# A change to a kernel

A Trainium2 kernel in raw Bass. Each change is traced through the code before it is run; then its result is given, and at the end why.

## The inputs

From the reference program:

~~~python
D_MODEL = 1024
BATCH = 1
SEQ = 512
DEPTH = 1
N_MEM = 256
GRID_W = 64
HY_W = 512
NA_HEADS = 8
NA_HEAD_DIM = 64
NA_W = NA_HEADS * NA_HEAD_DIM
NA_WIN_ROWS = 8
NA_WIN_COLS = 16
SC_W = 512
XA_HEADS = 4
XA_HEAD_DIM = D_MODEL // XA_HEADS
D_FF = 2816
HY_ORDER = 2
HY_EMB = 33
HY_HIDDEN = 64
HY_FAST_DECAY = 0.3
HY_SLOW_DECAY = 1.5
HY_TARGET = 1e-2
N_BRANCH = 3
EPS = 1e-6
PROJ_W = 3 * HY_W + 3 * NA_W + 3 * SC_W + N_BRANCH * D_MODEL
N_META = 16
BLK = 128
META_BLK = BLK
MLA_HEADS = 6
MLA_Q_RANK = 256
MLA_KV_RANK = 128
MLA_NOPE = 64
MLA_ROPE = 32
MLA_V = 64
ROPE_THETA = 10000.0
DIFF_HEADS = 4
DIFF_QK = 32
DIFF_V = 2 * DIFF_QK
SWA_HEADS = 6
SWA_KV_HEADS = 2
SWA_HD = 64
WINDOW = 128
REL_BUCKETS = 32
REL_MAX_DIST = 128
N_BIAS_HEADS = DIFF_HEADS + SWA_HEADS
D_FF_2 = -(-(8 * D_MODEL) // (3 * 256)) * 256
NEG_INF = -1e30
D_IN = sum(IN_WIDTHS)
IN_OFFSETS = tuple(sum(IN_WIDTHS[:i + 1]) for i in range(len(IN_WIDTHS) - 1))
_drawn_inputs = setup_inputs
def setup_inputs(seed=0):
    out = dict(first_inputs(seed))
    for name, value in second_inputs(seed + 1).items():
        if name != "x":
            out[name + "_2"] = value
    return out
def setup_inputs(seed=0):
    import zlib
    import numpy as np
    out = dict(_drawn_inputs(seed))
    spreads = {}
    factors = {'gate_bias': 8.0,
     'hy_b1': 8.0,
     'hy_b2': 8.0,
     'hy_freq': 8.0,
     'na_rpb': 8.0,
     'attn_norm_2': 8.0,
     'mla_q_norm_2': 8.0,
     'mla_kv_norm_2': 8.0,
     'diff_lambda_2': 64.0,
     'diff_subln_2': 45.752,
     'swa_sinks_2': 8.0,
     'ffn_norm_2': 6.951,
     'final_norm_2': 8.103}
    for name, (base, spread) in spreads.items():
        noise = np.random.default_rng([zlib.crc32(name.encode()), seed]).standard_normal(out[name].shape)
        drawn = base * np.exp(spread * noise) if base else spread * noise
        out[name] = __import__('jax').numpy.asarray(drawn.astype(out[name].dtype))
    for name, factor in factors.items():
        out[name] = (out[name] * factor).astype(out[name].dtype)
    return out
~~~

## The kernel

This version passes the check below. Parts that the changes do not touch are left out, as marked.

~~~python
import math
from itertools import islice
import numpy as np
import concourse.bass as bass
from concourse import mybir
F32 = mybir.dt.float32
F32R = mybir.dt.float32r
ALU = mybir.AluOpType
ACT = mybir.ActivationFunctionType
AX = mybir.AxisListType
L = 512
LK = 528
D = 1024
# ... lines 14 to 44 left out
        self.hi, self.lo = hi, lo
# ... lines 46 to 55 left out
    def says(self, *what, by=1):
        self.n += by
        for w in what:
            if w is not None:
                self.when[w] = (self, self.n)
        return self.sem, by
# ... lines 62 to 66 left out
    def wait_ge(self, *what):
        for w in what:
            if w is None or self.counting:
                continue
            sig, n = self.when[w]
            if n > self.had.get(id(sig), 0):
                self.had[id(sig)] = n
                self.e.wait_ge(sig.sem, n)
class Ring:
    def __init__(self, place, items, first=None):
        self.place, self.items, self.n = place, list(items), 0
        self.had = dict.fromkeys(items, first)
    def take(self, name):
        i = self.items[self.n % len(self.items)]
        self.n += 1
        old, self.had[i], self.place[name] = self.had[i], ("gone", name), i
        return i, old
# ... lines 84 to 104 left out
    free, end, orders = dict.fromkeys(todo, 0.0), {}, {e: [] for e in todo}
# ... lines 106 to 116 left out
        at, _, e, task = best
        todo[e].remove(task)
        orders[e].append(task[1])
        free[e] = end[e, task[1]] = at + task[2]
    return orders
def program(nc, A, out, park):
    when, place, order, last_of = {}, {}, [], {}
# ... lines 124 to 130 left out
    def sb(name, shape, dt=F32, at=None):
        size = 4 * math.prod(shape[1:])
        size = -(-size // 32) * 32
        off = top[0] if at is None else at
# ... lines 135 to 137 left out
    def pair(name, shape, at=None):
# ... lines 139 to 151 left out
    ident = sb("ident", [128, 128])
    ones = sb("ones", [128, 128])
# ... lines 154 to 159 left out
    rstd = sb("rstd", [128, LK])
    rh_at = top[0]
    rh = sb("rh", [128, LK])
    rts = sb("rt", [128, 8])
    sums_at = top[0]
    sums = sb("sums", [128, 2, L])
    acc, eighth = sums[:, 0, :], sums[:, 1, :]
# ... lines 167 to 170 left out
    T = [sb(f"tmp{i}", [128, LK])[:] for i in range(6)]
    small = sb("small", [128, 64])
    EPS_AP, LAM = small[:, 0:1], small[:, 1:2]
# ... lines 174 to 195 left out
    G1 = Area(shared).pair("G1", [128, 22, L])
# ... lines 197 to 240 left out
    ratio, spread = y01[:, 0, :], y01[:, 1, :].rearrange("p (a b) -> p a b", a=4)
# ... lines 242 to 246 left out
    ps = nc.alloc_psum_tensor("ps", [128, 8, 512], F32)
    psf = ps[:].rearrange("p a b -> p (a b)")
    def P(name, i=0, n=1):
        return par[:, PCOL[name] + i:PCOL[name] + i + n]
# ... lines 251 to 255 left out
    products = signal("pe_products")
    zf_in, w12_in, dec_in, meta_in = (signal(f"{n}_landed") for n in ("zf", "w12", "dec", "meta"))
    squared = signal("act_squares")
    added_pool, added_dve = signal("pool_square_sums"), signal("dve_square_sums")
    roots, scales = signal("act_roots"), signal("dve_scales")
    h_hi, h_lo = signal("act_h_hi"), signal("dve_h_lo")
    act_part, dve_part, pool_part = signal("act_steps"), signal("dve_steps"), signal("pool_steps")
    act_out, dve_out = signal("act_evacuated"), signal("dve_evacuated")
    bank_had, bank_at = {}, {}
    def bank(name, ring):
        i = ring.items[ring.n % len(ring.items)]
        ring.n += 1
        old, bank_had[i], bank_at[name] = bank_had.get(i), name, i
        if old is not None:
            pe.wait_ge(("free", old))
        return ps[:, i, :]
    def out_of(name):
        return ps[:, bank_at.get(name, 0), :]
# ... lines 274 to 295 left out
            dve.e.tensor_tensor(w.lo, raw[n % NRAW][:], w.hi, ALU.subtract).then_inc(*lo_made.says(("lo", n)))
# ... lines 297 to 324 left out
        def next(self):
            if self.n % 8 == 0:
                self.c = chunk_pe(self.name)
            b = self.n % 8
            self.n += 1
            return ws(self.c)[:, b * 128:(b + 1) * 128]
        def says(self):
            return [over(self.c)] if self.n % 8 == 0 or self.n == self.total else []
# ... lines 333 to 335 left out
        def next(self, k=1):
            for _ in range(k):
                if self.n % 8 == 0:
                    self.chunk()
                self.n += 1
    def mm(o, a, b, start, stop):
        pe.e.matmul(o, a.hi, b.hi, start=start, stop=False, skip_group_check=True)
        pe.e.matmul(o, a.hi, b.lo, start=False, stop=False, skip_group_check=True)
        return pe.e.matmul(o, a.lo, b.hi, start=False, stop=stop, skip_group_check=True)
    def mm32(o, a, b, start=True, stop=True):
        return pe.e.matmul(o, a, b, start=start, stop=stop, skip_group_check=True)
    def tile(o, blocks, nk, rhs, name, ready=None, beside=lambda k: None):
# ... lines 348 to 357 left out
        at = 0
# ... lines 359 to 363 left out
    def square(v, m, src, W, prev, last=False, slots=None):
        if m == 0:
            if prev is not None:
                act.wait_ge(("sum", prev))
            act.e.activation(acc[:, 0:W], src, ACT.Square).then_inc(*squared.says(("sq", v, 0)))
        elif last and m == 7:
            if prev is not None:
                act.wait_ge(("sum", prev))
            act.e.activation(eighth[:, 0:W], src, ACT.Square).then_inc(*squared.says(("sq", v, 7)))
        else:
            i, old = slots.take(("sq", v, m))
            act.wait_ge(old)
            act.e.activation(T[i][:, 0:W], src, ACT.Square).then_inc(*squared.says(("sq", v, m)))
    def load_roots():
        act.e.activation(small[:, 8:9], EPS_AP, ACT.Sqrt)
    def add_square(line, sig, v, m, W):
        line.wait_ge(("sq", v, m), ("added", v, m - 1) if m > 1 else ("sq", v, 0))
        line.e.tensor_tensor(acc[:, 0:W], acc[:, 0:W], T[place.get(("sq", v, m), 0)][:, 0:W], ALU.add).then_inc(
            *sig.says(("added", v, m), ("gone", ("sq", v, m))))
    def total(v, W, o, n, last, mat=None):
        mat = ones[:] if mat is None else mat
        pe.wait_ge(("added", v, n - 1 - last) if n - 1 - last > 0 else ("sq", v, 0))
        i = mm32(o[:, 0:W], mat, acc[:, 0:W], True, not last)
        if last:
            pe.wait_ge(("sq", v, n - 1))
            i = mm32(o[:, 0:W], mat, eighth[:, 0:W], False, True)
        i.then_inc(*products.says(("sum", v), ("done", ("sum", v))))
    def root(v, W, n, o):
        act.wait_ge(("sum", v))
        act.e.activation(o, out_of(("sum", v))[:, 0:W], ACT.Sqrt, scale=1.0 / n, bias=EPS_AP).then_inc(
            *roots.says(("root", v), ("free", ("sum", v))))
    def inverse(v, o):
        dve.wait_ge(("root", v))
        dve.e.reciprocal(o, o).then_inc(*scales.says(("scale", v)))
    def total_of_tokens(v, o, of=4, part=0):
        ats = [128 * (of * part + j) for j in range(of)]
        pe.wait_ge(("added", key(v), added_tiles(v)))
        for j, at in enumerate(ats):
            mm32(o[:, j:j + 1], acc[:, at:at + 128], ones[:, 0:1], j == 0, False)
        for m in range(added_tiles(v) + 1, 7):
            pe.wait_ge(("sq", v, m))
            for j, at in enumerate(ats):
                mm32(o[:, j:j + 1], T[place.get(("sq", v, m), 0)][:, at:at + 128], ones[:, 0:1], False, False)
# ... lines 407 to 413 stand in the diff
        return v if isinstance(v, str) else v[0]
    def rt(v):
        at = 4 if key(v)[0] == "n" else 0
        return rts[:, at:at + 4] if isinstance(v, str) else rts[:, at + 2 * v[1]:at + 2 * v[1] + 2]
    def root_of_tokens(v, n):
        act.wait_ge(("sum", v))
        act.e.activation(rt(v), out_of(("sum", v))[:, 0:rt(v).shape[1]], ACT.Sqrt, scale=1.0 / n, bias=EPS_AP).then_inc(
            *roots.says(("root", v), ("free", ("sum", v))))
    def inverse_of_tokens(v):
        dve.wait_ge(("root", v))
        dve.e.reciprocal(rt(v), rt(v)).then_inc(*scales.says(("token scale", v)))
    def spread_tokens(v, o):
        pe.wait_ge(("token scale", v))
        n = rt(v).shape[1]
        for j in range(n):
            i = mm32(o[:, 128 * j:128 * j + 128], rt(v)[:, j:j + 1].broadcast_to([128, 128]), ident[:], j == 0, j == n - 1)
        i.then_inc(*products.says(("done", ("spread", v))))
    def scale_of_tokens(v, o):
        act.wait_ge(("done", ("spread", v)))
        act.e.activation(o, out_of(("spread", v)), ACT.Copy).then_inc(*act_out.says(("scale", v), ("free", ("spread", v))))
    def first_three(blocks, products_of, between=lambda: None):
# ... lines 435 to 455 left out
    rings = {}
# ... lines 457 to 474 left out
    def h_part(v, m, gain, dst, ready, freed):
        act.wait_ge(ready, freed)
        act.e.activation(dst.hi, x[:, m, :], ACT.Copy, scale=P(gain, m)).then_inc(*h_hi.says(("h hi", v, m)))
    def h_rest(v, m, gain, dst):
        dve.wait_ge(("h hi", v, m))
        dve.e.scalar_tensor_tensor(dst.lo, x[:, m, :], P(gain, m), dst.hi, ALU.mult, ALU.subtract).then_inc(
# ... lines 481 to 491 left out
    S_, D_ = KY[:, 0:4, :], KY[:, 4:8, :]
# ... lines 493 to 501 left out
    def hyena_pe():
        main = Ring(place, range(8))
        blocks, vblocks = Blocks("w_hy", 96), Blocks("w_nav", 32)
        pe.wait_ge("zf", "w12")
        mm32(bank("f1", main)[0:64], w12[0:33, 0:64], zf).then_inc(*products.says(("done", "f1")))
        def hy(m):
            tile(bank(("hy", m), main), blocks, 8, hk, ("hy", m), lambda k: ("h", "n0", k))
            if m == 1:
                o = bank("f2", main)
                pe.wait_ge(("sin", 1))
                mm32(o, w12[:, 64:192], hh[0:64, 1, :]).then_inc(*products.says(("done", "f2")))
# ... lines 513 to 520 left out
        def s(o, tt, i):
# ... lines 522 to 526 left out
            mm(b, (HS, HD)[i][:, tt * 128:(tt + 1) * 128], ws(n)[:, o * 512:(o + 1) * 512], True, True).then_inc(
# ... lines 528 to 593 left out
        lo, hi = ("Z", o, q, 0), ("Z", o, q, 1)
        return ("U", o, q, 0), ("F",) + hi, ("F",) + lo, ("G",) + lo
    def hyena_act():
# ... lines 597 to 610 left out
        def begun(t):
            if t == ("hy", 1):
# ... lines 613 to 616 left out
                act.e.activation(HD.hi, hh[:, 2, :], ACT.Copy, scale=P("sign")).then_inc(*act_part.says(("H hi", 1)))
# ... lines 618 to 621 left out
            if t == ("hy", 4):
                act.wait_ge("meta", ("sum", "n0"))
                act.e.activation(meta_sq, meta.rearrange("p a b -> p (a b)"), ACT.Square).then_inc(
# ... lines 625 to 629 left out
        def first(t):
            if t[0] == "hy":
                m = t[1]
                act.wait_ge(("scaled", t), "mt" if m == 11 else None)
                act.e.activation(vx(m), t_slot(t)[:, 0:L], ACT.Copy, scale=P("hy_short", 12 + m)).then_inc(
# ... lines 635 to 662 left out
    def hyena_dve():
        dve.e.memset(EPS_AP, EPS).then_inc(*dve_part.says("eps"))
# ... lines 665 to 676 left out
        def begun(t):
            if t == ("hy", 1):
# ... lines 679 to 684 left out
                dve.e.scalar_tensor_tensor(HD.lo, hh[:, 2, :], P("sign"), HD.hi, ALU.mult, ALU.subtract).then_inc(
# ... lines 686 to 702 left out
        def first(t):
            if t[0] == "hy":
                m = t[1]
                i, old = passing.take(t)
# ... lines 707 to 709 left out
            elif t[0] == "s":
                _, o, tt, i = t
                s, old = kept.take(t)
# ... lines 713 to 769 left out
        def second(t):
# ... lines 771 to 774 left out
            elif t[0] == "s":
                _, o, tt, i = t
                dst = (S_, D_)[i][:, tt, :]
# ... lines 778 to 781 left out
    def sine(b, n, i, bias, freq, slots):
# ... lines 783 to 788 left out
        s, old = slots.take(("turns", i))
# ... lines 790 to 809 left out
    def hyena_pool():
# ... lines 811 to 820 left out
        for o in range(2):
            for q in range(2):
                u = ("U", o, q)
                for up in range(2):
                    t = ("Z", o, q, up)
                    for i, (name, op) in enumerate((("F", ALU.subtract), ("G", ALU.add))):
                        s, old = ring.take((name,) + t)
# ... lines 828 to 833 left out
                s, old = ring.take(u + (0,))
# ... lines 835 to 870 left out
    def na_order(part, copies_first=False):
# ... lines 872 to 1018 left out
    def na_dve():
        qblocks, sblocks = Follow(chunk_dve), Follow(chunk_dve)
        kept, passing = Ring(place, range(4), ("done", ("y", 1, 1))), rings["passing"]
        def scaled(t, ring):
            i, old = ring.take(t)
# ... lines 1024 to 1026 left out
                dve.e.tensor_tensor(u, out_of(t), rh[:, 0:L], ALU.mult).then_inc(*dve_out.says(("free", t), ("scaled", t)))
# ... lines 1028 to 1069 left out
                dve.e.tensor_tensor_reduce(naP(t, a), out_of(("S", t, a))[:, 0:256], nab[hd % 4][:, o:o + 256], -1.0, 3e38,
                                           ALU.add, ALU.min, stat(t, 0)[:, a:a + 1]).then_inc(
                    *dve_out.says(("free", ("S", t, a)), ("neg", t, a)))
# ... lines 1073 to 1087 left out
    def na_pool():
        def bias(hd):
# ... lines 1090 to 1103 left out
            pool.e.tensor_tensor(g, g, xi, ALU.mult).then_inc(*pool_part.says(("sc y", m), ("gone", ("sc", m, 1))))
# ... lines 1105 to 1109 left out
        nothing = lambda t: None
# ... lines 1111 to 1129 left out
    early, late = slice(0, 256), slice(256, 512)
# ... lines 1131 to 1157 left out
    def merge_pe():
        main, blocks = rings["main"], Blocks("w_merge", 288)
# ... lines 1160 to 1177 left out
        seven = [main.items[(main.n + i) % 7] for i in range(7)]
        ring_p, ring_r, ring_q, ring_b = (Ring(place, seven[a:b]) for a, b in ((0, 1), (1, 2), (2, 4), (4, 7)))
        first = fence["gates"] = used["pe"]
# ... lines 1181 to 1223 left out
    def merge_act():
        blocks = Follow(chunk_act)
# ... lines 1226 to 1250 left out
        for i in range(4):
            act.wait_ge(("mem", i // 2), ("sum", "meta"), ("gone", ("qk", 3, 1)), ("yb", 3))
            act.e.activation(MEM_SQUARES[i], (mgh, mgl)[i // 2][:, 6 + i % 2, :], ACT.Square).then_inc(
# ... lines 1254 to 1307 left out
    def merge_dve():
        blocks = Follow(chunk_dve)
        scale = rh[:, 0:L]
# ... lines 1311 to 1324 left out
        def added(s, j):
            if s % 3:
                o = gate_sum(tile_of(s, j))
                dve.wait_ge(("gated", s, j), ("added in", s - 1, j) if s % 3 == 2 else ("gated", s - 1, j))
# ... lines 1329 to 1364 left out
        def c21(s):
            u = gate_slot(s, 1)
            dve.wait_ge(("done", ("gates A22", s)), ("m1", ("gates", s)))
            dve.e.tensor_tensor(u[:, early], gm1_of(s), out_of(("gQ", s))[:, 0:256], ALU.subtract).then_inc(
# ... lines 1369 to 1397 left out
        for i in range(8):
            dve.wait_ge(("scale", "mem"))
            dve.e.scalar_tensor_tensor(me(i), me(i), P("mem_norm", i), rstd[:, 0:256], ALU.mult, ALU.mult).then_inc(
# ... lines 1401 to 1414 left out
        for s in GATED:
# ... lines 1416 to 1430 left out
            dve.e.tensor_tensor(u[:, early], out_of(("gP", s))[:, 0:256], scale[:, early], ALU.mult).then_inc(
# ... lines 1432 to 1474 left out
    def merge_pool():
# ... lines 1476 to 1487 left out
        for i in range(1, 4):
            pool.wait_ge(("sq", "mem", 0), ("sq", "mem", i), ("added", "mem", i - 1) if i > 1 else None)
            pool.e.tensor_tensor(acc, acc, MEM_SQUARES[i], ALU.add).then_inc(*added_pool.says(("added", "mem", i)))
# ... lines 1491 to 1501 left out
    def gates_sp():
        def row_sum_in(s, *ready):
            sp.wait_ge(*ready)
            sp.e.dma_start(row_sum_of(s), A["w_merge"][3 * s][:, 0:512]).then_inc(
                *s1_in[(s - 3) % 2].says(("s1 in", ("gates", s)), by=16))
        def chunk_in(s, i):
            n = chunk_of(s, i)
            sp.wait_ge(raw_after.get(n, ("lo", n - NRAW)))
            sp.e.dma_start(raw[n % NRAW][:], A["w_merge"][3 * s - 1 + i]).then_inc(*raw_in[n % NRAW].says(("raw", n), by=16))
        row_sum_in(3, ("done", ("over", 3)))
        for s in GATED:
            chunk_in(s, 0)
            chunk_in(s, 1)
            if s < LATE:
                row_sum_in(s + 1, ("S4 lo", ("gates", s - 1)) if s > 3 else ("me", 7))
# ... lines 1517 to 1528 stand in the diff
        square(v, m, out_of((v, m)), L, prev, True, rings["act T"])
        if m < taken_off(v):
            act.wait_ge(Y01_FREE[v])
# ... lines 1532 to 1555 stand in the diff
                dve.wait_ge(("rs", v, 0))
                dve.e.tensor_tensor(x[:, 0, :], x[:, 0, :], T[i][:, 0:L], ALU.add).then_inc(
                    *dve_part.says(("x", v, 0), ("gone", ("rs", v, 0))))
            else:
                dve.wait_ge(("scale", v), old, ("off", v, m) if off else None)
# ... lines 1561 to 1568 stand in the diff
        h_rest(nv, 6, ngain, dst(6))
        h_rest(nv, 7, ngain, dst(7))
    def taken_off(v):
        return 6 if v == "r1" else 2
    def off_bank(m):
        return y01[:, m, :] if m < 2 else xaP[m // 2 - 1][:].rearrange("p a b -> p (a b)")[:, 512 * (m % 2):512 * (m % 2) + 512]
    def residual_pool(v, nv, again):
        for m in range(1, 8):
            pool.wait_ge(("rs", v, m), ("x", "again", m) if again else None)
            pool.e.tensor_tensor(x[:, m, :], x[:, m, :], t_slot(("rs", v, m))[:, 0:L], ALU.add).then_inc(
                *pool_part.says(("x", v, m), ("gone", ("rs", v, m))))
        squares_pool(nv)
    def squares_pool(v):
        for m in range(1, added_tiles(v) + 1):
            add_square(pool, added_pool, v, m, L)
    H_FREE = {"n2": ("done", ("gates A22", 11)), "n4": ("done", ("xq", 7)), "n6": "up 1", "n8": "w_out_2"}
    Y01_FREE = {"r1": ("mn", 7), "r3": ("off done", "r1"), "r5": ("off done", "r3")}
# ... lines 1586 to 1589 left out
    xaT = [[Pair(*(sb(f"xaT{z}{kc}{i}", [128, L], F32R, at)[:] for i, at in enumerate(xaT_at[z][kc]))) for kc in range(2)]
# ... lines 1591 to 1641 left out
        main = rings["main"]
# ... lines 1643 to 1667 left out
                tile(bank(("r1", m), main), oblocks, 8, lambda k: mg[:, k, :], ("r1", m), lambda k: ("mg", k))
# ... lines 1669 to 1677 left out
        blocks = Blocks("xa_wq", 64)
# ... lines 1679 to 1685 left out
        tile(bank(("xq", 3), xq_banks), blocks, 8, hk, ("xq", 3), lambda k: ("h", "n2", k))
# ... lines 1687 to 1728 left out
    def query_hi(m):
        act.wait_ge(("scaled", ("xq", m)))
        act.e.activation(XQ[:, m, :].hi, t_slot(("xq", m))[:, 0:L], ACT.Copy, scale=1.0 / 16).then_inc(
            *act_part.says(("q hi", m)))
    def xa_act():
# ... lines 1734 to 1752 left out
        def exponential(hd, j):
            s = xast[:, hd % 2, :]
            act.wait_ge(("xneg", hd, j), ("xa turned", hd - 2) if hd > 1 else None)
            act.e.activation(xaP[hd % 2][:, j, :], out_of(("xS", hd, j))[:, 0:256], ACT.Exp, bias=s[:, 4 + j:5 + j],
                             accum_out=s[:, 8 + j:9 + j]).then_inc(*act_out.says(("xP", hd, j), ("free", ("xS", hd, j))))
# ... lines 1758 to 1782 left out
    def query_scaled(m):
        i, old = rings["dve T"].take(("xq", m))
        dve.wait_ge(("done", ("xq", m)), ("scale", "n2"), old)
        dve.e.tensor_tensor(T[i][:, 0:L], out_of(("xq", m)), rh[:, 0:L], ALU.mult).then_inc(
            *dve_out.says(("free", ("xq", m)), ("scaled", ("xq", m))))
    def query_lo(m):
        dve.wait_ge(("q hi", m))
        dve.e.scalar_tensor_tensor(XQ[:, m, :].lo, t_slot(("xq", m))[:, 0:L], 1.0 / 16, XQ[:, m, :].hi, ALU.mult,
                                   ALU.subtract).then_inc(*dve_part.says(("q", m), ("gone", ("xq", m))))
    def xa_dve():
# ... lines 1793 to 1819 left out
        def divided(hd, j):
            s, P = xast[:, hd % 2, :], xaP[hd % 2][:, j, :]
# ... lines 1822 to 1824 left out
            dve.e.tensor_scalar(P, P, s[:, 12 + j:13 + j], None, ALU.mult).then_inc(*dve_part.says(("xa over", hd, j)))
# ... lines 1826 to 1835 left out
        for what, *of in XA_BY["DVE"]:
            if what == "chunk":
                chunk_dve()
            elif what == "scaled":
                query_scaled(*of)
            elif what == "lo":
                query_lo(*of)
            elif what == "v lo":
                value_lo(1, *of)
            elif what == "max":
                largest(*of)
            elif what == "over":
                divided(*of)
            elif what == "t lo":
                turned_lo(*of)
            else:
                output_lo(*of)
        f = Follow(chunk_dve)
        for m in range(8):
            f.next(8)
    def xa_pool():
        squares_pool("r1")
        residual_pool("r1", "n2", True)
        squares_pool("r3")
    def up_pe(v, name):
# ... lines 1861 to 1867 stand in the diff
        for i in range(1, 22):
            for j in range(1 if i == 1 else 0, 2):
                tile(bank((v, i, j), main), blocks, 8, hk, (v, i, j), lambda k: ("h", v, k))
                if (i, j) == (1, 1):
                    total_of_tokens(v, bank(("sum", v), rings["seven"]))
                elif (i, j) == (2, 1):
                    spread_tokens(v, bank(("spread", v), rings["seven"]))
    UP_CHUNKS = [8, 16, 16] + [16] * 18 + [8, 0]
    UP_LATE = [[] if i < 2 else [0, 1] if i == 2 else [i - 1] for i in range(23)]
    def ffn1_pe():
        residual_pe("r3")
# ... lines 1879 to 1888 stand in the diff
    def ffn1_act():
        f = Follow(chunk_act)
        residual_act("r3", "n4", "ng4", hm, lambda: f.next(8))
        kept = Ring(place, range(4), ("sum", "n4"))
        def finish(i):
            act.wait_ge(("glu", i))
            act.e.activation(G1[:, i, :].hi, t_slot(("u", i, 0))[:, 0:L], ACT.Copy).then_inc(*act_part.says(("G1 hi", i)))
        down = Follow(chunk_act)
        for n in range(23):
            f.next(UP_CHUNKS[n])
            if n == 22:
                down.next(8)
            if n == 2:
                root_of_tokens("n4", D)
                scale_of_tokens("n4", rh[:, 0:L])
            for i in UP_LATE[n]:
                f.next(8 if i == 1 else 0)
                for j in range(2):
                    s, old = kept.take(("u", i, j))
                    act.wait_ge(("scaled", ("n4", i, j)), old, ("gone", ("rs", "r3", 7)))
                    act.e.activation(T[s][:, 0:L], t_slot(("n4", i, j))[:, 0:L], ACT.Copy,
                                     scale=P("ffn_conv", 44 + j * 22 + i)).then_inc(*act_part.says(("middle", ("u", i, j))))
# ... lines 1911 to 1919 left out
        act.wait_ge(("done", ("n4", 21, 1)))
        for a in (0, 1):
            part = (h.hi, h.lo)[a]
            act.wait_ge("mt")
            act.e.activation(part[:, :, 0:16], part[:, :, L:LK], ACT.Copy).then_inc(*act_part.says(("h meta", a), "up 1"))
# ... lines 1925 to 1928 left out
    def ffn1_dve():
# ... lines 1930 to 1932 left out
        def finish(i):
            d = G1[:, i, :]
            dve.wait_ge(("G1 hi", i))
# ... lines 1936 to 1938 left out
        for n in range(23):
# ... lines 1940 to 1944 left out
            for i in UP_LATE[n]:
                f.next(8 if i == 1 else 0)
                for j in range(2):
                    t = ("n4", i, j)
                    s, old = passing.take(t)
                    dve.wait_ge(("done", t), ("scale", "n4"), old)
                    u = T[s][:, 0:L]
                    dve.e.tensor_tensor(u, out_of(t), rh[:, 0:L], ALU.mult).then_inc(
# ... lines 1953 to 1963 left out
    def ffn1_pool():
        residual_pool("r3", "n4", False)
        for i in range(22):
            u, v = t_slot(("u", i, 0))[:, 0:L], t_slot(("u", i, 1))[:, 0:L]
            pool.wait_ge(("gelu", i), ("uv", i, 1))
            pool.e.tensor_tensor(u, u, v, ALU.mult).then_inc(*pool_part.says(("glu", i), ("gone", ("u", i, 1))))
        squares_pool("r5")
    def out2_pe():
        main, blocks = rings["main"], Blocks("w_out_w", 32)
# ... lines 1973 to 2053 left out
    early, late = slice(0, 256), slice(256, 512)
    def ffn2_pe():
        main, blocks = rings["main"], Blocks("ffn_up_2", 16 * CLASSIC)
        first = [("n8", 0, 0), ("n8", 0, 1), ("n8", 1, 0)]
# ... lines 2058 to 2066 left out
        blocks = down_pe(last_x4)
        w_last = []
        for part in range(2):
# ... lines 2070 to 2082 left out
    DOWN_B = []
    for b in range(2):
        (a, z), (c, y) = DOWN_FIRST[b], DOWN_SECOND[b]
        first = G2f[:, a:z, :]
# ... lines 2087 to 2115 left out
    def down_pe(last_x4):
        main = rings["main"]
        def classic(blocks, parts, beside=lambda n: None):
# ... lines 2119 to 2138 left out
        def units(b):
            first = fence["down", b] = used["pe"]
# ... lines 2141 to 2168 left out
        blocks = Blocks("w_down", 24)
# ... lines 2170 to 2173 left out
        main = rings["main"]
# ... lines 2175 to 2254 left out
        for part in range(2):
# ... lines 2256 to 2381 left out
    def ffn2_dve():
        f = rings["f"]
        kept = Ring(place, range(4), ("added", "n8", 6))
        def evacuate(i, js=range(2)):
            for j in js:
                t = ("n8", i, j)
                s, old = kept.take(t)
# ... lines 2389 to 2437 left out
        for part in range(2):
# ... lines 2439 to 2487 left out
    def less_both(b, i):
        of, less = (5, DOWN_B[b][0]) if i == 2 else (2, DOWN_B[b][2])
# ... lines 2490 to 2618 left out
    def fast_dve(behind_w):
        def c22(p):
            dve.wait_ge(("done", ("M7", p)), ("w", p), ("gone", ("n8", p - 2, 1)))
            dve.e.tensor_tensor(up_of(p)[:, late], w_at, out_of(("Q", p))[:, 0:256], ALU.subtract).then_inc(
                *dve_out.says(("c22", p)))
        def c21(p):
            dve.wait_ge(("done", ("X4", p)), ("m1", p), ("gone", ("n8", p - 2, 1)))
            dve.e.tensor_tensor(up_of(p)[:, early], m1_of(p), out_of(("Q", p))[:, 0:256], ALU.subtract).then_inc(
                *dve_out.says(("c21", p), ("free", ("Q", p))))
        for p in FAST:
# ... lines 2629 to 2652 left out
            dve.wait_ge(("done", ("M3", p)), ("y", p), ("gone", ("n8", p - 2, 0)))
# ... lines 2654 to 2662 left out
    def ffn2_pool():
# ... lines 2664 to 2681 left out
        for p in FAST:
# ... lines 2683 to 2688 left out
            if p > CLASSIC:
                pool.wait_ge(("silu early", p - 1), ("silu late", p - 1), ("c22", p - 1), ("c21", p - 1))
                glu(p - 1)
        pool.wait_ge(("silu early", LAST), ("silu late", LAST), ("c22", LAST), ("c21", LAST))
# ... lines 2693 to 2758 left out
    def send(line, part, m):
        at = slice(256 * part, 256 * part + 256)
        line.wait_ge(("out", part, m))
        line.e.dma_start(out[m][:, at], x[:, m, at]).then_inc(*out_in[m][part].says(("stored", part, m), by=16))
# ... lines 2763 to 2787 left out
    def keys_pe(name, blocks, beside=lambda k: None):
        main = rings["main"]
        o = [bank((name, i), main) for i in range(2)]
        for k in range(8):
            beside(k)
            w = blocks.next()
            pe.wait_ge(("h", "n6", k))
            for i, c in enumerate(HALVES):
                last = mm(o[i][:, 0:264], w, hall(k)[:, c], k == 0, k == 7)
            what = blocks.says() + ([("done", (name, 0))] if k == 7 else [])
            if what:
                last.then_inc(*products.says(*what))
    def latent_pe():
        main = rings["main"]
        residual_pe("r5")
        pe.wait_ge(("h meta", 1))
        blocks = Blocks("w_lat", 32)
# ... lines 2805 to 2811 stand in the diff
            for i, c in enumerate(HALVES):
                last = mm(o[t][i][:, 0:264], w, hall(k)[:, c], k == 0, k == 7)
            return last, ("kv", 0)
        first_three(blocks, step)
        keys_pe("kr", blocks, lambda k: total_of_tokens("n6", bank(("sum", "n6"), rings["seven"])) if k == 6 else None)
        spread_tokens("n6", bank(("spread", "n6"), rings["seven"]))
        wv = [bank(("wv", tt), main) for tt in range(5)]
        for k2 in range(4):
            n = chunk_pe("w_v2")
            for i in range(2):
                for tt, (a, m) in enumerate(FIVE):
                    last = mm(wv[tt][0:m, 0:384], hall(2 * k2 + i)[:, a:a + m],
                              ws(n)[:, i * 512:i * 512 + 384], k2 == 0 and i == 0, k2 == 3 and i == 1)
            last.then_inc(*products.says(over(n), ("done", ("wv", k2))))
            if k2 == 1:
                total("cq", L, bank(("sum", "cq"), rings["seven"]), 2, False)
            elif k2 > 1:
                v = ("kv", k2 - 2)
                o_sum = bank(("sum", v), rings["seven"])
                pe.wait_ge(("sq", v))
                mm32(o_sum[:, 0:264], ones[:], kv_squares[k2 - 2]).then_inc(*products.says(("sum", v), ("done", ("sum", v))))
# ... lines 2833 to 2848 left out
    def key_part(p, i, o, w):
        pe.wait_ge(("ckv", i))
        mm(o[:, 0:264], w, ckv[:, HALVES[i]], True, True).then_inc(*products.says(("done", ("kn", p, i))))
    def query_part(t, p, k, o):
        blocks = rings["dense"][2]
# ... lines 2854 to 2859 left out
    def scale_at(name, i, u, c, *ready):
        dve.wait_ge(("done", (name, 0)), ("scale", "n6"), *ready)
        dve.e.tensor_tensor(u, out_of((name, i))[:, 0:264], rh[:, c], ALU.mult).then_inc(
            *dve_out.says(("free", (name, i)), ("scaled", (name, i))))
    SC = 96 ** -0.5
    def made_hi(d, src, key, *ready, scale=1.0):
        act.wait_ge(*ready)
        act.e.activation(d.hi, src, ACT.Copy, scale=scale).then_inc(*act_part.says(key))
# ... lines 2868 to 2895 left out
    def latent_act():
# ... lines 2897 to 2900 left out
        for t, to, w in RAW:
            act.wait_ge(("done", t if t[0] == "cq" else ("kv", 0)))
            act.e.activation(to, out_of(t)[:, 0:w], ACT.Copy).then_inc(*act_out.says(("raw", t), ("free", t)))
# ... lines 2904 to 2906 left out
        for m in range(2):
            act.wait_ge(("scaled", ("cq", m)))
            square("cq", m, crx[m][:, 0:L], L, "n6", False, slots)
        for m in range(2):
            act.wait_ge(("scaled", ("kv", m)), ("sum", "n6"))
            act.e.activation(kv_squares[m], crx[2][:, HALVES[m]], ACT.Square).then_inc(*squared.says(("sq", ("kv", m))))
# ... lines 2913 to 2916 left out
        for m in range(2):
            act.wait_ge(("cq g", m))
# ... lines 2919 to 2924 left out
        for tt in range(5):
            m = 128 if tt < 4 else 16
            act.wait_ge(("done", ("wv", 3)), ("token scale", "n6"))
            act.e.activation(V2[0:m, tt, :], out_of(("wv", tt))[0:m, 0:384], ACT.Copy,
                             scale=rt("n6")[:, tt:tt + 1] if tt < 4 else 1.0).then_inc(
# ... lines 2930 to 2954 left out
    def rope_dve(name, src, W, c, o, f, emptied=None):
# ... lines 2956 to 2960 left out
        dve.e.tensor_tensor(o, o, f, ALU.add).then_inc(*dve_part.says(("rope",) + name, ("gone", ("rope f", name))))
    def latent_dve():
# ... lines 2963 to 2975 left out
        dve.wait_ge(("scaled", ("n4", 21, 1)))
        dve.e.memset(rh[:, 0:16], 1.0).then_inc(*dve_part.says("ones before"))
# ... lines 2978 to 2980 left out
        dve.wait_ge("ones before", ("scale", "n6"))
        for t, to, w in RAW:
            dve.wait_ge(("raw", t))
            dve.e.tensor_tensor(to, to, rh[:, 16:LK] if t[0] == "cq" else rh[:, HALVES[t[1]]], ALU.mult).then_inc(
                *dve_part.says(("scaled", t)))
        chunk_dve()
        for i, c in enumerate(HALVES):
            s, old = ring.take(("kr", i))
# ... lines 2989 to 2998 left out
        for m in range(2):
            d = crx[m][:, 0:L]
            dve.wait_ge(("scale", "cq"))
            dve.e.scalar_tensor_tensor(d, d, P("q_norm_2", m), rstd[:, 0:L], ALU.mult, ALU.mult).then_inc(
# ... lines 3003 to 3005 left out
        for m in range(2):
# ... lines 3007 to 3009 left out
            dve.wait_ge(("scale", ("kv", m)))
            dve.e.scalar_tensor_tensor(d, d, P("kv_norm_2"), kv_roots[m], ALU.mult, ALU.mult).then_inc(
# ... lines 3012 to 3014 left out
        for m in range(2):
            fd.next(8)
            for i, c in enumerate(HALVES):
                s, old = ring.take((("dk", m), i))
# ... lines 3019 to 3038 left out
    def latent_pool():
        residual_pool("r5", "n6", False)
        pool.wait_ge(("done", ("r5", 7)))
        pool.e.dma_start(tab[:], A["rope"]).then_inc(*rope_in.says("rope table", by=16))
        for m in range(8):
            pool.wait_ge(("x", "r5", m))
# ... lines 3045 to 3076 left out
    def numbers(u, at, n=2):
# ... lines 3078 to 3092 left out
    DENSE = [("sk", 0), ("sk", 1), ("kn", 2, 0), ("kn", 2, 1), ("qn", 2), ("qr", 2)] + [("q2", m) for m in range(5)]
# ... lines 3094 to 3109 left out
    def attention_order():
# ... lines 3111 to 3118 left out
        for step in base:
            what, u, c = step
            first = {("M", 2, 0): ("qr", 2), ("D", 0, 0): DENSE[-1]}.get(u if what == "scores" else None)
# ... lines 3122 to 3174 left out
        at, tail = 0, []
# ... lines 3176 to 3256 left out
                add("PE", step, 0.13 * n + 0.1, *([("DVE", ("difference", u, None))] if u[0] == "D" else exps(u)),
                    chain("PE", step, "T"))
# ... lines 3259 to 3307 left out
    def attention_pe():
        rs, rt, ro, rd = [Ring(place, [i]) for i in range(4)], Ring(place, (4, 5)), Ring(place, [6]), Ring(place, [7])
        dblocks, sblocks, qblocks, mblocks, oblocks = rings["dense"]
        def scores(u, cs):
# ... lines 3312 to 3337 left out
            of = terms[cs[0]][0]
# ... lines 3339 to 3452 left out
    def attention_act():
# ... lines 3454 to 3456 left out
        def scores(u, cs):
# ... lines 3458 to 3461 left out
            if u[0] == "W":
                for a in range(2):
                    act.e.activation(numbers(u, 8 + a, 1), numbers(u, a, 1), ACT.Exp,
                                     bias=P("sinks", w_head(heads(u)[a]))).then_inc(*act_part.says(("sunk", u)))
# ... lines 3466 to 3533 left out
        at = 16 + 8 * u[1] + 2 * u[2]
# ... lines 3535 to 3786 left out
def blocks_of(w):
    K, M = w.shape
# ... lines 3789 to 3806 left out
def layout(i):
    f = np.float32
    A = {}
    sq = {k: (v[0] if v.ndim and v.shape[0] == 1 and k not in ("x", "mem") else v) for k, v in i.items()}
# ... lines 3811 to 3899 left out
    at = np.concatenate([low, 511 - low], 1).reshape(4, 128)
# ... lines 3901 to 3918 left out
    key = np.r_[0:144, 0:272][None, :]
# ... lines 3920 to 3946 left out
~~~

## The check

Each version is built for the chip and then run in the instruction-level simulator with its race detector on. The run must end, and the outputs must be finite and agree with the reference within bounds. A version can fail by a data race, a semaphore race, a deadlock, NaN or inf, wrong values, a read of memory that it has not written, or a refusal by the build. The simulator fills memory that was never written with NaN and refuses most reads of bytes that still belong to an earlier tile.

## Change 1, to the kernel above

~~~diff
--- before.py
+++ after.py
@@ -407,7 +407,7 @@
         pe.wait_ge(("sq", v, 7))
         for j, at in enumerate(ats):
             i = mm32(o[:, j:j + 1], eighth[:, at:at + 128], ones[:, 0:1], False, j == of - 1)
-        i.then_inc(*products.says(("sum", v), ("done", ("sum", v))))
+        i.then_inc(*products.says(("sum", v), ("done", ("sum", v)), ("sum", key(v)) if part else None))
     def added_tiles(v):
         return 5 if v == "n2" else 6
     def key(v):
@@ -1517,12 +1517,47 @@
             chunk_in(s, 2)
     def outputs_pe(v, name, total_blocks, nk, part, ready):
         main, blocks = rings["main"], Blocks(name, total_blocks)
-        for m in range(8):
+        for m in range(7):
             tile(bank((v, m), main), blocks, nk, lambda k: part[:, k, :], (v, m), ready)
+        last_by_halves(v, bank((v, 7, 0), main), bank((v, 7, 1), main), blocks, lambda k: part[:, k, :], ready, True)
+    PARTS = [slice(0, 256), slice(256, 512)]
+    def last_by_halves(v, o0, o1, blocks, of, ready, first):
+        w = [blocks.next() for k in range(8)]
+        for part, o in enumerate((o0, o1)):
+            for k in range(8):
+                if part == 0:
+                    pe.wait_ge(ready(k))
+                i = mm(o[:, 0:256], w[k], of(k)[:, PARTS[part]], first and k == 0, k == 7)
+                if (part, k) == (1, 2):
+                    total_of_tokens((v, 0), bank(("sum", (v, 0)), rings["seven"]), 2, 0)
+                elif (part, k) == (1, 5):
+                    spread_tokens((v, 0), bank(("spread", (v, 0)), rings["seven"]))
+            if part == 0:
+                i.then_inc(*products.says(("done", (v, 7, 0))))
+        i.then_inc(*products.says(("done", (v, 7, 1)), ("done", (v, 7)), *blocks.says()))
     def residual_pe(v):
-        total_of_tokens(v, bank(("sum", v), rings["seven"]))
-        spread_tokens(v, bank(("spread", v), rings["seven"]))
+        total_of_tokens((v, 1), bank(("sum", (v, 1)), rings["seven"]), 2, 1)
+        spread_tokens((v, 1), bank(("spread", (v, 1)), rings["seven"]))
+    def scale_of_half(v, part):
+        act.wait_ge(("done", ("spread", (v, part))), ("rs", v, (0, part)))
+        act.e.activation(rstd[:, PARTS[part]], out_of(("spread", (v, part)))[:, 0:256], ACT.Copy).then_inc(
+            *act_out.says(("free", ("spread", (v, part))), ("scale", v) if part else None))
+    RH_FREE = {"r3": ("scaled", ("xq", 7)), "r5": ("scaled", ("n4", 21, 1))}
     def outputs_act(v, m, prev):
+        if m == 7 and v != "r1":
+            load_roots()
+            for part, at in enumerate(PARTS):
+                act.wait_ge(("done", (v, 7, part)), ("sum", prev))
+                act.e.activation(eighth[:, at], out_of((v, 7, part))[:, 0:256], ACT.Square).then_inc(
+                    *squared.says(("sq", (v, part), 7)))
+                if part == 0:
+                    act.wait_ge(RH_FREE[v])
+                    act.e.activation(rh[:, at], out_of((v, 7, 0))[:, 0:256], ACT.Copy).then_inc(
+                        *act_out.says(("free", (v, 7, 0)), ("off", v, 7)))
+                root_of_tokens((v, part), D)
+                if part == 0:
+                    scale_of_half(v, 0)
+            return
         if m == 7:
             load_roots()
         act.wait_ge(("done", (v, m)))
@@ -1532,24 +1567,56 @@
             act.e.activation(off_bank(m), out_of((v, m)), ACT.Copy).then_inc(
                 *act_out.says(("free", (v, m)), ("off", v, m)))
     def residual_act(v, nv, gain, dst, early, beside=lambda m: None):
-        root_of_tokens(v, D)
+        if v == "r1":
+            root_of_tokens(v, D)
         early()
-        act.wait_ge(("rs", v, 0))
-        scale_of_tokens(v, rstd[:, 0:L])
+        for part, at in enumerate(PARTS if v != "r1" else []):
+            if part:
+                scale_of_half(v, 1)
+            act.wait_ge(("x", v, (0, part)), H_FREE[nv])
+            act.e.activation(dst(0)[:, at].hi, x[:, 0, at], ACT.Copy, scale=P(gain, 0)).then_inc(
+                *h_hi.says(("h hi", nv, (0, part)), ("h hi", nv, 0) if part else None))
+        if v == "r1":
+            act.wait_ge(("rs", v, 0))
+            scale_of_tokens(v, rstd[:, 0:L])
         slots = Ring(place, SQUARES[nv])
         for m in range(8):
             beside(m)
             if m == 7:
                 load_roots()
-            h_part(nv, m, gain, dst(m), ("x", v, m), H_FREE[nv])
+            if m or v == "r1":
+                h_part(nv, m, gain, dst(m), ("x", v, m), H_FREE[nv])
             square(nv, m, x[:, m, :], L, v, True, slots)
     def residual_dve(v, gain, nv, ngain, dst, early, beside=lambda m: None, again=False):
-        inverse_of_tokens(v)
-        early()
+        if v == "r1":
+            inverse_of_tokens(v)
+            early()
+        def rest_of_half(part):
+            at = PARTS[part]
+            dve.wait_ge(("h hi", nv, (0, part)))
+            dve.e.scalar_tensor_tensor(dst(0)[:, at].lo, x[:, 0, at], P(ngain, 0), dst(0)[:, at].hi, ALU.mult,
+                                       ALU.subtract).then_inc(*h_lo.says(("h", nv, 0) if part else None))
         for m in range(8):
             i, old = rings["dve T"].take(("rs", v, m))
             off = m < taken_off(v)
-            if m == 0:
+            if m == 0 and v != "r1":
+                for part, at in enumerate(PARTS):
+                    inverse_of_tokens((v, part))
+                    dve.wait_ge(("done", ("spread", (v, part))), old, ("off", v, 0))
+                    dve.e.scalar_tensor_tensor(T[i][:, at], off_bank(0)[:, at], P(gain, 0), out_of(("spread", (v, part)))[:, 0:256],
+                                               ALU.mult, ALU.mult).then_inc(
+                        *dve_out.says(("rs", v, (0, part)), *((("rs", v, 0), ("off done", v)) if part else (None,))))
+                    dve.wait_ge(("rs", v, (0, part)))
+                    dve.e.tensor_tensor(x[:, 0, at], x[:, 0, at], T[i][:, at], ALU.add).then_inc(
+                        *dve_part.says(("x", v, (0, part)), *((("x", v, 0), ("gone", ("rs", v, 0))) if part else (None,))))
+                rest_of_half(0)
+            elif m == 7 and v != "r1":
+                dve.wait_ge(("scale", v), old, ("off", v, 7))
+                dve.e.scalar_tensor_tensor(T[i][:, 0:256], rh[:, 0:256], P(gain, 7), rstd[:, 0:256], ALU.mult, ALU.mult).then_inc(
+                    *dve_part.says(None))
+                dve.e.scalar_tensor_tensor(T[i][:, 256:512], out_of((v, 7, 1))[:, 0:256], P(gain, 7), rstd[:, 256:512],
+                                           ALU.mult, ALU.mult).then_inc(*dve_out.says(("rs", v, 7), ("free", (v, 7, 1))))
+            elif m == 0:
                 dve.wait_ge(("done", ("spread", v)), old, ("off", v, 0), ("x", "again", 0) if again else None)
                 dve.e.scalar_tensor_tensor(T[i][:, 0:L], off_bank(0), P(gain, 0), out_of(("spread", v)), ALU.mult,
                                            ALU.mult).then_inc(*dve_out.says(("rs", v, 0), ("off done", v)))
@@ -1561,8 +1628,12 @@
                 dve.e.scalar_tensor_tensor(T[i][:, 0:L], off_bank(m) if off else out_of((v, m)), P(gain, m), rstd[:, 0:L],
                                            ALU.mult, ALU.mult).then_inc(
                     *dve_out.says(("rs", v, m), ("off done", v) if off else ("free", (v, m))))
-            if m == 1:
+            if m == 1 and v != "r1":
+                rest_of_half(1)
+            elif m == 1:
                 h_rest(nv, 0, ngain, dst(0))
+            elif m == 2 and v != "r1":
+                early()
             elif m > 2:
                 h_rest(nv, m - 2, ngain, dst(m - 2))
             beside(m)
@@ -1861,7 +1932,9 @@
         main, blocks = rings["main"], Blocks(name, 352)
         first = [(v, 0, 0), (v, 0, 1), (v, 1, 0)]
         def step(t, k, w):
-            o = bank(first[t], main) if k == 0 else out_of(first[t])
+            if k == 0:
+                o = bank(first[t], main if t else Ring(place, [bank_at["r3", 7, 0]]))
+            o = out_of(first[t])
             pe.wait_ge(("h", v, k))
             return mm(o, w, hk(k), k == 0, k == 7), first[t]
         first_three(blocks, step)
@@ -1879,10 +1952,19 @@
         up_pe("n4", "ffn_up")
         main, blocks = rings["main"], Blocks("ffn_down", 176)
         for m, k in DOWN:
-            o = bank(("r5", m), main) if k == 0 else out_of(("r5", m))
+            if (m, k) == (7, 14):
+                last_by_halves("r5", o7[0], o7[1], blocks, lambda k: G1[:, 14 + k, :], lambda k: ("G1", 14 + k), False)
+                break
             w = blocks.next()
             pe.wait_ge(("G1", k))
-            i = mm(o, w, G1[:, k, :], k == 0, k == 21)
+            if m == 7:
+                if k == 0:
+                    o7 = bank(("r5", 7, 0), main), bank(("r5", 7, 1), main)
+                for part in range(2):
+                    i = mm(o7[part][:, 0:256], w, G1[:, k, PARTS[part]], k == 0, False)
+            else:
+                o = bank(("r5", m), main) if k == 0 else out_of(("r5", m))
+                i = mm(o, w, G1[:, k, :], k == 0, k == 21)
             what = blocks.says() + ([("done", ("r5", m))] if k == 21 else [])
             if what:
                 i.then_inc(*products.says(*what))
@@ -2805,7 +2887,7 @@
         o = {}
         def step(t, k, w):
             if k == 0:
-                o[t] = [bank(("cq", t), main)] if t < 2 else [bank(("kv", i), main) for i in range(2)]
+                o[t] = [bank(("cq", t), main if t else Ring(place, [bank_at["r5", 7, 0]]))] if t < 2 else [bank(("kv", i), main) for i in range(2)]
             pe.wait_ge(("h", "n6", k))
             if t < 2:
                 return mm(o[t][0], w, hq(k), k == 0, k == 7), ("cq", t)
~~~

### Trace

1. Hunks in order.
- `total_of_tokens` also says `("sum", key(v))` when `part` is 1.
- `outputs_pe` runs seven tiles. `last_by_halves` then computes tile 7 as two 256-column banks, with sum and spread of half 0 inside.
- `residual_pe` handles half 1.
- `scale_of_half` fills `rstd` by halves. `RH_FREE` guards `rh`. `outputs_act` at m=7 squares both halves and parks half 0 in `rh[:,0:256]`.
- `residual_act` and `residual_dve` split tile 0. `residual_dve` splits tile 7 and moves `early()` to m=2.
- `up_pe` and `latent_pe` put their first output in the bank of `(v,7,0)`.
- `ffn1_pe` accumulates m=7 in `o7` and breaks at (7,14).

2. Token sums. For v=("r3",0), `ats` is 0,128; for ("r3",1) it is 256,384. `key` gives "r3" and `added_tiles` gives 6, so `range(7,7)` is empty. The waits are `("added","r3",6)` and `("sq",(v,part),7)`; the latter is said in `outputs_act`. `rt` gives `rts[:,0:2]` and `rts[:,2:4]`, which do not overlap. The n4 square of tile 0 overwrites `acc` only after `("sum","r3")`, said by part 1, the last reader in PE order.

3. Do PE, ACT and DVE form a cycle around half 0? PE says `("done",(v,7,0))` after k=7 of part 0. ACT squares, copies to `rh`, then needs `("sum",(v,0))`. PE issues that at (1,2), with nothing needed but the ACT square and the Pool sums. The spread at (1,5) needs `("token scale",(v,0))`, from DVE's first `inverse_of_tokens`. Its bank, if shared with the sum, needs the free said by `root_of_tokens`. DVE makes rs of half 0, and ACT's `scale_of_half(v,0)` waits for it and frees the spread bank. ACT then meets half 1, whose PE work is behind nothing ACT still owes. The chain ends.

4. Half 1: `residual_pe` needs the spread(v,0) free, already said before ACT's second square. DVE waits root (v,1), then spread (v,1). ACT's half-0 h hi needs `("x",v,(0,0))`, issued on DVE before half 1. `scale_of_half(v,1)` needs rs half 1, and DVE's `rest_of_half(0)` comes later. No edge points back.

5. Simultaneous PSUM reads? On the spread bank, ACT waits `("rs",v,(0,part))`, so DVE has finished. Bank (v,7,0) is read only by ACT. Bank (v,7,1) is squared by ACT, then read by DVE after `("scale",v)`, an ACT increment later than that square. The accesses are ordered.

6. Accumulation flags. The halves lie in two banks, each beginning with `start` at its own k=0. For r5, `first` is False, and k=14..21 continues groups begun in `o7`. The interleaved sum and spread use `rings["seven"]`, whose items are unseen; `bank` waits for its old tenant in any case. `DOWN` is left out. Taken as ending with (7,14)..(7,21), block 168 is a multiple of 8, so the eight `blocks.next()` calls draw one chunk, and `blocks.says()` releases it after the last matmul.

7. Banks. Assuming seven main slots, r3 takes nine: (7,0) in the bank of tile 0 and (7,1) in that of tile 1, both taken off by ACT into `off_bank`. The first up output goes to the bank of (7,0), freed by the `rh` copy. The next main slot is tile 2's, freed by `("rs","r3",2)`, the slot the second output had before. The one-item ring still passes through `bank_had`, so the free wait remains. The same holds for `cq` 0.

8. `rh` for r3: the waits are `("scaled",("xq",7))` and `("done",("r3",7,0))`. The r3 products follow every attention product in PE order, hence every query scaling. The n4 scale rewrites `rh` only after `("sum","n4")`, which needs x tile 7, which needs rs 7, the reader. That closes r3.

9. `rh` for r5: `dve.e.memset(rh[:, 0:16], 1.0)` in `latent_dve` touches bytes that ACT now writes. If `residual_dve` precedes it, DVE has already waited `("off","r5",7)` and `("h hi","n6",7)`, which follows rs 7, so read and write are both past and the ones survive to `scale_at`. If the memset came first, nothing would order it with ACT's copy, since `RH_FREE["r5"]` names only the n4 scaling. The `residual_dve` call stands in left-out lines, on one side of the memset or the other. The PE and Pool functions of this stage begin with their residual call. No fault follows from printed lines.

10. Tile 7's two DVE writes: the first increments `dve_part` with `says(None)`, and the second says rs on `dve_out`. Pool reads all of `T[i][:,0:L]` after only the second. The Trainium skill's PSUM page calls the VectorE queue strict FIFO, and its VectorE page says the next op does not start until the pipeline empties, though one that is not held starts earlier. It also warns that the drain is no visibility fence for a direct successor's read. Here the reader is Pool, behind the semaphore of the later instruction. First-half data should be complete, and later `dve_part` counts simply grow by one.

11. `rstd` half 0 is overwritten while older readers exist? ACT waits on DVE's current rs half 0, which is behind all earlier DVE reads. `T[i]` waits `old` for both halves. The DVE x add waits on its own rs, so that RAW is covered.

12. Moving `early()`: DVE now converts its first chunk after rs 2. Before it, DVE needs `("scale",v)` and h hi halves, all ahead of ACT's tile loop, plus Pool adds. ACT's own early chunk needs its slot free, and PE reaches `over` without DVE's new chunk. PE needs that chunk only for the next stage. No cycle appears.

13. Names: `("scale",v)`, `("x",v,0)`, `("rs",v,0)`, `("h",nv,0)`, `("h hi",nv,0)` and `("done",("r5",7))` are all still said. `says` and `wait_ge` skip None. r1 keeps its old ACT and DVE path; its PE sum call is left out. New operands are PSUM or SBUF slices on ACT and DVE, which are legal.

14. Weighing: no certain fault is found. The riskiest new access is ACT's copy into `rh[:,0:256]` for r5 beside the memset. DVE's wait on `("off", v, 7)` closes it if the residual comes first, as the neighbouring stage functions suggest. Second is the two-signal write of step 10. The forecast is a pass.

Verdict before the run: it passes the check (chance of passing: 66 in 100).

### Result

The version passed the check.

## Why change 1 passed

A near version failed with a data race:

~~~text
PsumBankConflict: PSUM bank conflict (core 0): Activation READ(ps) and the earlier PE WRITE(ps) both use PSUM bank 0, partitions 0-31, and nothing orders them: the earlier instruction is PE instruction #3965 and engine Activation is only synchronized with PE instructions through #3953.
Prior Instruction I-9024 :  PE Matmult out=[dt.float32@ps_set+256:[[4096, 128], [1, 256]]] in=[dt.float32r@mg_h_78_set+1792:[[4096, 128], [1, 256]], dt.float32r@ws2_l_62_set+384:[[1024, 128], [1, 128]]] start_tensor_calc=False stop_tensor_calc=False tile_size=(128, 128) tile_position=(0, 0) 
[cut]
~~~

From that version to this one (the hunks that bear on the fault; 4 others are left out):

~~~diff
--- before.py
+++ after.py
@@ -1520,50 +1520,42 @@
         for m in range(7):
             tile(bank((v, m), main), blocks, nk, lambda k: part[:, k, :], (v, m), ready)
-        last_by_halves(v, bank((v, 7), main), blocks, lambda k: part[:, k, :], ready, True)
+        last_by_halves(v, bank((v, 7, 0), main), bank((v, 7, 1), main), blocks, lambda k: part[:, k, :], ready, True)
     PARTS = [slice(0, 256), slice(256, 512)]
-    def last_by_halves(v, o, blocks, of, ready, first):
+    def last_by_halves(v, o0, o1, blocks, of, ready, first):
         w = [blocks.next() for k in range(8)]
-        for part, at in enumerate(PARTS):
+        for part, o in enumerate((o0, o1)):
             for k in range(8):
                 if part == 0:
                     pe.wait_ge(ready(k))
-                i = mm(o[:, at], w[k], of(k)[:, at], first and part == 0 and k == 0, k == 7)
-                if part == 1 and k == 3:
-                    bank(("spread", v), rings["seven"])
-                    total_of_half(v, 0)
+                i = mm(o[:, 0:256], w[k], of(k)[:, PARTS[part]], first and k == 0, k == 7)
+                if (part, k) == (1, 2):
+                    total_of_tokens((v, 0), bank(("sum", (v, 0)), rings["seven"]), 2, 0)
+                elif (part, k) == (1, 5):
+                    spread_tokens((v, 0), bank(("spread", (v, 0)), rings["seven"]))
             if part == 0:
                 i.then_inc(*products.says(("done", (v, 7, 0))))
-        i.then_inc(*products.says(("done", (v, 7)), *blocks.says()))
-    def sums_of_half(v, part):
-        return out_of(("spread", v))[:, 256 + 2 * part:258 + 2 * part]
-    def total_of_half(v, part):
-        o = sums_of_half(v, part)
-        pe.wait_ge(("added", v, 6))
-        for j in range(2):
-            mm32(o[:, j:j + 1], acc[:, 256 * part + 128 * j:256 * part + 128 * j + 128], ones[:, 0:1], part == 0 and j == 0, False)
-        pe.wait_ge(("sq", v, (7, part)))
-        for j in range(2):
-            i = mm32(o[:, j:j + 1], eighth[:, 256 * part + 128 * j:256 * part + 128 * j + 128], ones[:, 0:1], False, j == 1)
-        i.then_inc(*products.says(("sum", (v, part)), ("sum", v) if part else None))
-    def spread_half(v, part):
-        pe.wait_ge(("token scale", (v, part)))
-        o = out_of(("spread", v))[:, PARTS[part]]
-        for j in range(2):
-            i = mm32(o[:, 128 * j:128 * j + 128], rt((v, part))[:, j:j + 1].broadcast_to([128, 128]), ident[:], j == 0, j == 1)
-        i.then_inc(*products.says(("done", ("spread", (v, part))), ("done", ("spread", v)) if part else None))
+        i.then_inc(*products.says(("done", (v, 7, 1)), ("done", (v, 7)), *blocks.says()))
     def residual_pe(v):
-        spread_half(v, 0)
-        total_of_half(v, 1)
-        spread_half(v, 1)
+        total_of_tokens((v, 1), bank(("sum", (v, 1)), rings["seven"]), 2, 1)
+        spread_tokens((v, 1), bank(("spread", (v, 1)), rings["seven"]))
+    def scale_of_half(v, part):
+        act.wait_ge(("done", ("spread", (v, part))), ("rs", v, (0, part)))
+        act.e.activation(rstd[:, PARTS[part]], out_of(("spread", (v, part)))[:, 0:256], ACT.Copy).then_inc(
+            *act_out.says(("free", ("spread", (v, part))), ("scale", v) if part else None))
+    RH_FREE = {"r3": ("scaled", ("xq", 7)), "r5": ("scaled", ("n4", 21, 1))}
     def outputs_act(v, m, prev):
         if m == 7 and v != "r1":
             load_roots()
-            act.wait_ge(("sum", prev))
             for part, at in enumerate(PARTS):
-                act.wait_ge(("done", (v, 7) if part else (v, 7, 0)))
-                act.e.activation(eighth[:, at], out_of((v, 7))[:, at], ACT.Square).then_inc(*squared.says(("sq", v, (7, part))))
-                act.wait_ge(("sum", (v, part)))
-                act.e.activation(rt((v, part)), sums_of_half(v, part), ACT.Sqrt, scale=1.0 / D, bias=EPS_AP).then_inc(
-                    *roots.says(("root", (v, part))))
+                act.wait_ge(("done", (v, 7, part)), ("sum", prev))
+                act.e.activation(eighth[:, at], out_of((v, 7, part))[:, 0:256], ACT.Square).then_inc(
+                    *squared.says(("sq", (v, part), 7)))
+                if part == 0:
+                    act.wait_ge(RH_FREE[v])
+                    act.e.activation(rh[:, at], out_of((v, 7, 0))[:, 0:256], ACT.Copy).then_inc(
+                        *act_out.says(("free", (v, 7, 0)), ("off", v, 7)))
+                root_of_tokens((v, part), D)
+                if part == 0:
+                    scale_of_half(v, 0)
             return
         if m == 7:
@@ -1613,6 +1604,6 @@
                     inverse_of_tokens((v, part))
                     dve.wait_ge(("done", ("spread", (v, part))), old, ("off", v, 0))
-                    dve.e.scalar_tensor_tensor(T[i][:, at], off_bank(0)[:, at], P(gain, 0), out_of(("spread", v))[:, at], ALU.mult,
-                                               ALU.mult).then_inc(
+                    dve.e.scalar_tensor_tensor(T[i][:, at], off_bank(0)[:, at], P(gain, 0), out_of(("spread", (v, part)))[:, 0:256],
+                                               ALU.mult, ALU.mult).then_inc(
                         *dve_out.says(("rs", v, (0, part)), *((("rs", v, 0), ("off done", v)) if part else (None,))))
                     dve.wait_ge(("rs", v, (0, part)))
@@ -1620,4 +1611,10 @@
                         *dve_part.says(("x", v, (0, part)), *((("x", v, 0), ("gone", ("rs", v, 0))) if part else (None,))))
                 rest_of_half(0)
+            elif m == 7 and v != "r1":
+                dve.wait_ge(("scale", v), old, ("off", v, 7))
+                dve.e.scalar_tensor_tensor(T[i][:, 0:256], rh[:, 0:256], P(gain, 7), rstd[:, 0:256], ALU.mult, ALU.mult).then_inc(
+                    *dve_part.says(None))
+                dve.e.scalar_tensor_tensor(T[i][:, 256:512], out_of((v, 7, 1))[:, 0:256], P(gain, 7), rstd[:, 256:512],
+                                           ALU.mult, ALU.mult).then_inc(*dve_out.says(("rs", v, 7), ("free", (v, 7, 1))))
             elif m == 0:
                 dve.wait_ge(("done", ("spread", v)), old, ("off", v, 0), ("x", "again", 0) if again else None)
@@ -1954,11 +1953,17 @@
         main, blocks = rings["main"], Blocks("ffn_down", 176)
         for m, k in DOWN:
-            o = bank(("r5", m), main) if k == 0 else out_of(("r5", m))
             if (m, k) == (7, 14):
-                last_by_halves("r5", o, blocks, lambda k: G1[:, 14 + k, :], lambda k: ("G1", 14 + k), False)
+                last_by_halves("r5", o7[0], o7[1], blocks, lambda k: G1[:, 14 + k, :], lambda k: ("G1", 14 + k), False)
                 break
             w = blocks.next()
             pe.wait_ge(("G1", k))
-            i = mm(o, w, G1[:, k, :], k == 0, k == 21)
+            if m == 7:
+                if k == 0:
+                    o7 = bank(("r5", 7, 0), main), bank(("r5", 7, 1), main)
+                for part in range(2):
+                    i = mm(o7[part][:, 0:256], w, G1[:, k, PARTS[part]], k == 0, False)
+            else:
+                o = bank(("r5", m), main) if k == 0 else out_of(("r5", m))
+                i = mm(o, w, G1[:, k, :], k == 0, k == 21)
             what = blocks.says() + ([("done", ("r5", m))] if k == 21 else [])
             if what:
~~~

The risk is ACT reading half 0 of the last tile while PE still computes half 1. ACT starts after `("done", (v, 7, 0))`, said with half 1 unfinished, so nothing holds PE back from its next products of half 1. What keeps it right is `last_by_halves(v, bank((v, 7, 0), main), bank((v, 7, 1), main), ...)` with `o[:, 0:256]`: the halves occupy separate banks. For r5, `o7` does the same.

The near version passed one `bank((v, 7), main)` and wrote `o[:, at]`. Its message fits exactly: output offset 256 is half 1, and input offset 1792 = 3·512 + 256 is k = 3. `ws2_l` with `mg_h` is the third product of `mm`. Four k of three products are 12 matmuls, and 3953 + 12 = 3965. PE #3953 is therefore the end of half 0. The Activation read is likely the Square of `eighth[:, at]`.

The rule, from the message and the PSUM page, is that sharing is judged by bank and 32-partition group, so disjoint columns do not help. The spread needed the same care: each half now takes its bank anew from `rings["seven"]`, whose items are not printed, and `scale_of_half` frees it after `("rs", v, (0, part))`, so a later tenant waits even if the bank is the same. The near version kept both halves in one tenancy of one bank.

The chip page reports a collision for TensorE writes against ScalarE reads in one bank. This kernel was not run on a chip.

The trace in hindsight. The forecast was right. Steps 5 and 6 carried it: separate banks for the halves, and ordered ACT and DVE reads. Neither set ACT's half 0 read against PE's half 1 writes, the exact pair that raced in the near version, so the main reason was only partly stated. Steps 6, 7, 9 and 12 rested partly on left-out lines or assumptions: the content of `DOWN`, seven main slots, the place of the `rh` memset, and the chunk conversions. The pass shows that no deadlock or reported race arises there, including `rh[:, 0:256]` and the pair of DVE writes signalled by the second one. It does not show how the chip behaves.

To carry over. When a PSUM tile is split so that one engine reads the first part while PE computes the second, check that the parts lie in different banks, because disjoint columns of one bank still conflict.
